# A change to a kernel

A Trainium2 kernel in Tile. Each change is traced through the code before it is run; then its result is given, and at the end why.

## The inputs

From the reference program:

~~~python
D_MODEL = 1024
BATCH = 1
SEQ = 512
DEPTH = 2
N_MIXERS = 2
N_LAYERS_A = (DEPTH + 1) // 2
N_LAYERS_B = DEPTH // 2
MLA_HEADS = 8
QK_NOPE = 128
QK_ROPE = 64
V_DIM = 128
Q_LORA = 384
KV_LORA = 256
ROPE_THETA = 10000.0
SWA_HEADS = 16
SWA_KV_HEADS = 4
SWA_HEAD_DIM = 64
WINDOW = 128
D_FF = 4 * D_MODEL
BLOCK_Q = 128
EPS = 1e-6
DEPTH_2 = 1
HEAD_DIM = 64
HEADS_PER_GROUP = 4
DILATED_GROUPS = ((128, 1), (512, 4), (2048, 16))
N_GROUPS = len(DILATED_GROUPS)
N_ATTN_HEADS = N_GROUPS * HEADS_PER_GROUP
ATTN_WIDTH = N_ATTN_HEADS * HEAD_DIM
ATTN_OUT_WIDTH = HEADS_PER_GROUP * HEAD_DIM
ROT_DIM = HEAD_DIM // 4
ROPE_THETA_2 = 500000.0
BLOCK = 128
POOL_WINDOWS = (2, 4, 8, 16)
POOL_GROUP_WIDTH = 128
POOL_WIDTH = len(POOL_WINDOWS) * POOL_GROUP_WIDTH
N_BRANCHES = 2
IN_WIDTH = 3 * ATTN_WIDTH + POOL_WIDTH + N_BRANCHES * D_MODEL
D_FF_2 = 2816
RMS_EPS = 1e-6
_drawn_inputs = setup_inputs
def setup_inputs(seed=0):
    out = dict(first_inputs(seed))
    for name, value in second_inputs(seed + 1).items():
        if name != "x":
            out[name + "_2"] = value
    return out
def setup_inputs(seed=0):
    import zlib
    import numpy as np
    out = dict(_drawn_inputs(seed))
    spreads = {}
    factors = {'g_mix': 5.706,
     'mla_g_q': 8.0,
     'mla_g_kv': 8.0,
     'swa_b_qkv': 8.0,
     'swa_sinks': 15.22,
     'swa_b_o': 8.0,
     'ffn1_norm_2': 6.457,
     'mix_norm_2': 6.213,
     'pool_scale_2': 18.306,
     'ffn2_norm_2': 25.495,
     'final_norm_2': 7.423}
    for name, (base, spread) in spreads.items():
        noise = np.random.default_rng([zlib.crc32(name.encode()), seed]).standard_normal(out[name].shape)
        drawn = base * np.exp(spread * noise) if base else spread * noise
        out[name] = __import__('jax').numpy.asarray(drawn.astype(out[name].dtype))
    for name, factor in factors.items():
        out[name] = (out[name] * factor).astype(out[name].dtype)
    return out
~~~

## The kernel

This version passes the check below. Parts that the changes do not touch are left out, as marked.

~~~python
from contextlib import ExitStack
import numpy as np
import concourse.bass as bass
import concourse.tile as tile
from concourse import mybir
from concourse._compat import with_exitstack
F32 = mybir.dt.float32
F32R = mybir.dt.float32r
I32 = mybir.dt.int32
AF = mybir.ActivationFunctionType
ALU = mybir.AluOpType
PSUM = bass.MemoryType.PSUM
T = 512
D = 1024
ND = D // 128
NB = T // 128
EPS = 1e-6
FULL = slice(0, T)
HALVES = (slice(0, T // 2), slice(T // 2, T))
# ... lines 20 to 22 left out
MLA_SCALE = 192.0 ** -0.5
POOL_WINDOWS = (2, 4, 8, 16)
RESIDUES = (1, 4, 4)
FF1_GROUPS = (8, 8, 8, 4, 4)
FF2_GROUPS = (6, 6, 6, 4)
_COLS = [
    ("b_ada", 96), ("g_mix", 16), ("g_mlp", 16), ("g_q", 3), ("g_kv", 2),
# ... lines 30 to 32 left out
_AT = {}
# ... lines 34 to 39 left out
    return t if r == 1 else t.rearrange("p (l r) -> p l r", r=r)
def _strided(t, r):
    return t if r == 1 else t.rearrange("p (r l) -> p l r", r=r)
def _tokens(t, b, r):
    if r == 1:
        return t[:, b * 128:b * 128 + 128]
    return t.rearrange("p (l r) -> p r l", r=r)[:, b]
class _Kernel:
    def __init__(self, ctx, tc, a, out, probe=None):
        self.nc, self.tc, self.a, self.out = tc.nc, tc, a, out
        self.sb = ctx.enter_context(tc.tile_pool(name="sb", bufs=1))
# ... lines 51 to 57 stand in the diff
        self.gains = {}
        self.weight_low = tc.nc.gpsimd
        self.bg = []
        self.jobs = []
    def tile(self, tag, shape=(128, T), dtype=F32, bufs=None):
        self.n += 1
        return self.sb.tile(list(shape), dtype, name=f"{tag}_{self.n}", tag=tag, bufs=bufs or self.bufs.get(tag, 1))
    def const(self, name, shape, dtype=F32):
        return self.sb.tile(list(shape), dtype, name=name, tag=name, bufs=1)
    def psum(self, tag, shape=(128, T)):
        self.n += 1
        return self.ps.tile(list(shape), F32, name=f"{tag}_{self.n}", tag=tag, bufs=2)
    def col(self, name, i=0, n=1):
        lo = _AT[name][0] + i
        return self.cols[:, lo:lo + n]
    def high(self, h, v, scale=None):
        if scale is None:
            self.nc.scalar.copy(h, v)
        else:
            self.nc.scalar.activation(h, v, AF.Copy, scale=scale)
    def low(self, l, v, h):
        self.nc.vector.tensor_tensor(out=l, in0=v, in1=h.bitcast(F32), op=ALU.subtract)
    def split(self, h, l, v):
        self.high(h, v)
        self.low(l, v, h)
    def pair(self, tag, shape=(128, T)):
        return self.tile(tag, shape, F32R), self.tile(tag, shape, F32R)
    def fpair(self, i):
        return self.pair("HA" if i < 5 else "HB")
# ... lines 87 to 95 stand in the diff
        self.high(h, w)
        self.weight_low.tensor_tensor(out=l, in0=w, in1=h.bitcast(F32), op=ALU.subtract)
        return h, l
    def weight(self, src, k, c=128):
        return self.wsplit(self.load(src, k, c), (k, c))
    def mm(self, out, lhsT, rhs, start, stop):
        self.nc.tensor.matmul(out, lhsT, rhs, start=start, stop=stop, skip_group_check=True)
    def mm3(self, out, wpair, xpair, start, stop):
        (wh, wl), (xh, xl) = wpair, xpair
        self.mm(out, wh, xh, start, False)
        self.mm(out, wh, xl, False, False)
        self.mm(out, wl, xh, False, stop)
    def product(self, out, w, xs, sl=FULL):
        n = len(xs)
        for k, (xh, xl) in enumerate(xs):
            self.mm3(out[:, sl], (w[0][:, k], w[1][:, k]), (xh[:, sl], xl[:, sl]), k == 0, k == n - 1)
    def products(self, todo, xs, halves):
        ws = [(self.weight(*src), self.psum(tag)) for src, tag in todo]
        for sl in HALVES if halves else (FULL,):
            for w, ps in ws:
                self.product(ps, w, xs, sl)
        return [ps for _, ps in ws]
    def push(self, job, first=False):
        self.jobs.insert(0 if first else len(self.jobs), job)
        return job
    def feed(self, n):
        while n and self.jobs:
            if next(self.jobs[0], None) is None:
                self.jobs.pop(0)
            else:
                n -= 1
    def until(self, job):
        while job in self.jobs:
            self.feed(1)
    def product_job(self, src, xs, done, tag="mm"):
        w = self.weight(src, len(xs))
        ps = self.psum(tag)
        for k, x in enumerate(xs):
            self.mm3(ps, (w[0][:, k], w[1][:, k]), x, k == 0, k == len(xs) - 1)
# ... lines 135 to 137 left out
    def partial_job(self, src, xs, js, update, tag="mm"):
        n = len(xs)
        for j in js:
            h, l = self.weight(src[j], n, 1024 // n)
            for c in range(8 // n):
                ps = self.psum(tag)
                cs = slice(c * 128, c * 128 + 128)
# ... lines 145 to 149 left out
    def rsqrt(self, v, n):
        nc = self.nc
        y = self.tile("nr_y", (128, 8), bufs=2)[:, :n]
        t = self.tile("nr_t", (128, 8))[:, :n]
        nc.vector.tensor_scalar(out=t.bitcast(I32), in0=v.bitcast(I32), scalar1=1, scalar2=None, op0=ALU.logical_shift_right)
        nc.vector.tensor_scalar(out=y.bitcast(I32), in0=t.bitcast(I32), scalar1=-1, scalar2=0x5F3759DF, op0=ALU.mult, op1=ALU.add)
        for _ in range(3):
            nc.vector.scalar_tensor_tensor(out=t, in0=y, scalar=-0.5, in1=y, op0=ALU.mult, op1=ALU.mult)
            nc.vector.tensor_tensor(out=t, in0=t, in1=v, op=ALU.mult)
            self.newton = nc.vector.scalar_tensor_tensor(out=y, in0=t, scalar=1.5, in1=y, op0=ALU.add, op1=ALU.mult)
        return y
    def square_sum(self, xs, sl=FULL, scale=None, tag="t1"):
# ... lines 162 to 164 left out
        for i, x in enumerate(xs):
            q = s if i == 0 else self.tile("t0")[:, :w]
            nc.scalar.activation(q, x[:, sl], AF.Square, scale=1.0 if scale is None else scale[:, i:i + 1])
            if i:
                nc.vector.tensor_tensor(out=s, in0=s, in1=q, op=ALU.add)
        return s
    def columns(self, s):
        ps = self.psum("aux")
        nb = s.shape[1] // 128
        for b in range(nb):
            self.mm(ps[:, b:b + 1], s[:, b * 128:b * 128 + 128], self.ones, True, True)
        return ps[:, :nb]
    def rms(self, sums, n):
        w = sums.shape[1]
        v = self.tile("nr_v", (128, 8))[:, :w]
        self.nc.vector.tensor_scalar(out=v, in0=sums, scalar1=1.0 / n, scalar2=EPS, op0=ALU.mult, op1=ALU.add)
        return self.rsqrt(v, w)
    def norm(self, xs, n, sl=FULL):
        return self.rms(self.columns(self.square_sum(xs, sl)), n)
    def spread(self, r, nb, rows=128):
        ps = self.psum("aux")
        for b in range(nb):
            self.nc.tensor.transpose(ps[:rows, b * 128:(b + 1) * 128], r[:, b:b + 1].to_broadcast([128, rows]), self.ident)
        return ps[:rows, :nb * 128]
# ... lines 189 to 218 stand in the diff
        return self.mod[layer][:, j:j + 1]
    def modulated(self, i, layer, which, rsb, out, sl=FULL):
        nc = self.nc
        key = layer, which, i
        if key not in self.gains:
            g = self.tile("G", (128, 1), bufs=10)
            gname = "g_mix" if which == 1 else "g_mlp"
            nc.vector.scalar_tensor_tensor(
                out=g, in0=self.mods(layer, f"sc{which}", i), scalar=1.0, in1=self.col(gname, layer * 8 + i),
                op0=ALU.add, op1=ALU.mult,
            )
            self.gains[key] = g
        sh = self.mods(layer, f"sh{which}", i)
        t = self.tile("t2")[:, :sl.stop - sl.start]
# ... lines 233 to 235 left out
        nc.vector.scalar_tensor_tensor(out=l, in0=t, scalar=sh, in1=h.bitcast(F32), op0=ALU.add, op1=ALU.subtract)
    def gained(self, i, gain, out, sl=FULL):
        h, l, x = out[0][:, sl], out[1][:, sl], self.x[i][:, sl]
        self.high(h, x, scale=gain)
        self.nc.vector.scalar_tensor_tensor(out=l, in0=x, scalar=gain, in1=h.bitcast(F32), op0=ALU.mult, op1=ALU.subtract)
    def mod_norm(self, layer, which):
        hs = []
        def step(sl):
            if not hs:
                hs.extend(self.fpair(i) for i in range(ND))
            rsb = self.spread(self.norm(self.x, D, sl), 2)
            for i in range(ND):
                self.modulated(i, layer, which, rsb, hs[i], sl)
        return hs, step
    def setup(self):
# ... lines 251 to 253 left out
        self.cond = self.tile("cond", (128, D))
        nc.sync.dma_start(self.cond, a["c"].partition_broadcast(128))
# ... lines 256 to 266 left out
        self.ada_ws = []
        self.bg = [(0, j + i) for i in range(8) for j in (8, 0)]
        self.ada_ahead(2)
        self.ident = self.const("ident", (128, 128))
        nc.sync.dma_start(self.ident, a["ident"])
        self.pos = self.tile("M3", (128, T // 2), I32)
        for h, sl in enumerate(HALVES):
            nc.sync.dma_start(self.pos[h * 64:h * 64 + 64], a["positions"][sl].partition_broadcast(64))
        self.mask = self.const("mask", (128, T))
    def rope_tables(self):
        nc = self.nc
        g = nc.vector
        ang, k, t = (self.tile("M3", (128, T // 2)) for _ in range(3))
        g.tensor_copy(ang, self.pos)
        g.tensor_scalar(out=ang, in0=ang, scalar1=self.col("inv_freq"), scalar2=None, op0=ALU.mult)
        magic = 1.5 * 2.0 ** 23
        two_pi = 2.0 * np.pi
        c1 = 6.28125
        c2 = float(np.float32(np.round((two_pi - c1) * 2 ** 21) / 2 ** 21))
        c3 = float(np.float32(two_pi - c1 - c2))
        g.tensor_scalar(out=k, in0=ang, scalar1=1.0 / two_pi, scalar2=magic, op0=ALU.mult, op1=ALU.add)
        r = ang
        for c in (c1, c2, c3):
            g.tensor_scalar(out=t, in0=k, scalar1=magic, scalar2=-c, op0=ALU.subtract, op1=ALU.mult)
            g.tensor_tensor(out=r, in0=r, in1=t, op=ALU.add)
        pi = float(np.nextafter(np.float32(np.pi), np.float32(0)))
        def wrap(v, sign):
            g.tensor_scalar(out=t, in0=v, scalar1=sign * pi, scalar2=-sign * two_pi, op0=ALU.is_gt if sign > 0 else ALU.is_lt, op1=ALU.mult)
            g.tensor_tensor(out=v, in0=v, in1=t, op=ALU.add)
        wrap(r, 1)
        wrap(r, -1)
        q = k
        g.tensor_scalar(out=q, in0=r, scalar1=float(np.pi / 2), scalar2=None, op0=ALU.add)
        wrap(q, 1)
        for v in (r, q):
            g.tensor_scalar(out=v, in0=v, scalar1=pi, scalar2=-pi, op0=ALU.min, op1=ALU.max)
        self.cos, self.sin = self.tile("tab"), self.tile("tab")
        for out, v, scale in ((self.sin, r, self.col("sin_sign")[0:64]), (self.cos, q, 1.0)):
            for h, sl in enumerate(HALVES):
                rows = slice(h * 64, h * 64 + 64)
# ... lines 307 to 320 stand in the diff
            self.high(t[own], v[own])
            self.low(t[other], v[own], t[own])
        return t0, t1
    def heads(self, v, tag, r=1):
        h, l = self.pair(tag)
        s = _natural(v, r)
        self.high(_strided(h, r), s)
        self.low(_strided(l, r), s, _strided(h, r))
        return h, l
    def scores(self, out, q, k, e, qs, ks):
        rows = slice(e * 64, e * 64 + 64)
        (qh, ql), (kh, kl) = q, k
        self.mm(out, qh[rows, qs], kh[rows, ks], True, False)
        self.mm(out, qh[rows, qs], kl[rows, ks], False, False)
        self.mm(out, ql[rows, qs], kh[rows, ks], False, True)
    def mla(self):
        nc, a = self.nc, self.a
        r = self.norm(self.x, D)
# ... lines 339 to 394 stand in the diff
            self.split(h, l, ps)
            return h, l
        def gated(n, ps, sl):
            self.add(n, ps[:, sl], sl, self.mods(0, "gt1", n))
        o = []
        ws, qr, vs, parts = {}, {}, {}, {}
        def turned(p):
            w = self.weight(a["mla_uqr"][p], 3)
            ps = self.psum("mm")
            for k in range(3):
                self.mm3(ps, (w[0][:, k], w[1][:, k]), cq[k], k == 0, k == 2)
# ... lines 406 to 416 stand in the diff
                    ps = self.psum("mm", (128, 2, 256))
# ... lines 418 to 424 stand in the diff
                vs[p].append((vh[:, b % 2], vl[:, b % 2]))
                if b % 2:
                    self.split(vh, vl, ps)
# ... lines 428 to 436 stand in the diff
                self.mm3(ps, (h[:, k, cs], l[:, k, cs]), x, k == 0, k == len(xs) - 1)
# ... lines 438 to 491 stand in the diff
            self.mm(ps[:, :n], qn[0][:, qs], kn[0][:, :n], True, False)
            self.mm(ps[:, :n], qn[0][:, qs], kn[1][:, :n], False, False)
            self.mm(ps[:, :n], qn[1][:, qs], kn[0][:, :n], False, False)
            self.mm(ps[:, :n], qr[:, qs], krp[0][:, :n], False, False)
            self.mm(ps[:, :n], qr[:, qs], krp[1][:, :n], False, True)
            s, m = self.tile("t1"), nm[:, i:i + 1]
            nc.vector.tensor_tensor_reduce(
                out=s[:, :n], in0=ps[:, :n], in1=self.mask[:, 384 - i * 128:512], scale=scales[:, i:i + 1],
# ... lines 500 to 526 stand in the diff
        rb = self.tile("t2")
        nc.scalar.copy(rb, self.spread(rw, NB))
        ops = self.psum("acc")
        for j in range(NB):
            n = T - j * 128
            at = (0, 0, 0, 384)[j]
            ph, pl = parts[(0, 1, 2, 1)[j]]
            self.mm3(ops[:, j * 128:], v[j], (ph[:, at:at + n], pl[:, at:at + n]), j == 0, j == NB - 1)
        nc.vector.tensor_tensor(out=rb, in0=ops, in1=rb, op=ALU.mult)
        h, l = self.pair("M1")
        self.split(h, l, rb)
        return h, l
    def partial(self, src, xs, js, update):
        n = len(xs)
        for j in js:
            h, l = self.weight(src[j], n, 1024 // n)
            for c in range(8 // n):
                ps = self.psum("acc")
                cs = slice(c * 128, c * 128 + 128)
                self.product(ps, (h[:, :, cs], l[:, :, cs]), xs)
                update(j * (8 // n) + c, ps, FULL)
    def tail(self, src, xs, update, after):
        self.weight_low = self.nc.vector
        ws = []
        k = len(xs)
        for j in range(k):
            if j < 3:
                h, l = self.weight(src[j], k, 1024 // k)
                ws += [(h[:, :, c:c + 128], l[:, :, c:c + 128]) for c in range(0, 1024 // k, 128)]
            else:
                w = self.load(src[j], 4, 256)
                for c in range(2):
                    h, l = self.tile("ph", (128, 4, 128), F32R), self.tile("pl", (128, 4, 128), F32R)
                    self.split(h, l, w[:, :, c * 128:c * 128 + 128])
                    ws.append((h, l))
        for sl in HALVES:
            for n in range(ND):
                ps = self.psum("acc")
                self.product(ps, ws[n], xs, sl)
                update(n, ps, sl)
            after(sl)
    def add(self, n, y, sl, gate):
        x = self.x[n][:, sl]
        self.nc.vector.scalar_tensor_tensor(out=x, in0=y, scalar=gate, in1=x, op0=ALU.mult, op1=ALU.add)
    def mlp(self, layer, hs, after):
# ... lines 572 to 575 left out
            r = self.tile("t0")
# ... lines 577 to 580 left out
        def gated(n, ps, sl):
            self.add(n, ps[:, sl], sl, self.mods(layer, "gt2", n))
        k = 0
        for g, n in enumerate(FF1_GROUPS):
            src = [(a["ff1"][layer * 32 + k + j], ND) for j in range(n)]
            if g == 0:
                for ps in self.products(list(zip(src[:3], ("mm", "mm", "s"))), hs, True):
                    mid(ps)
                src = src[3:]
# ... lines 590 to 592 left out
            last = g == len(FF1_GROUPS) - 1
            xs, src = mids[k:k + n], a[f"ff2_{layer}_{g}"]
# ... lines 595 to 606 left out
    def swa(self, hs):
# ... lines 608 to 621 left out
        def gated(n, ps, sl):
# ... lines 623 to 625 left out
        for _ in self.value_job(hs, a["swa_v"], 1, None, rows[:, 0:256], "M4", v):
# ... lines 627 to 637 left out
        def scores(c, e):
            hd = c // 4 * 8 + e * 4 + c % 4
            bias = self.tile("tab", (128, 256))
            nc.sync.dma_start(bias, a["alibi"][hd])
            nm, rw = (self.tile(t, (128, NB), bufs=4) for t in ("nm", "rw"))
            ps_ = self.band_scores(qs[c], ks[c // 4], e, bias, 0.125, nsink[:, hd:hd + 1], (nm, rw), "M2" if e else "P")
            se = self.tile("se", (128, NB), bufs=2)
            nc.scalar.activation(se, nm, AF.Exp, bias=sink[:, hd:hd + 1])
            nc.vector.tensor_tensor(out=rw, in0=rw, in1=se, op=ALU.add)
            nc.vector.reciprocal(rw, rw)
            return ps_, rw
        o = []
        with self.tc.manual_schedule(engines={mybir.EngineType.PE}):
            job = query(1)
            head = scores(0, 0)
            self.feed(2)
            for n in range(16):
                c, e = n // 2, n % 2
                p, rw = head
                pts = self.band_turned(p)
                self.feed(1)
                if n < 15:
                    if e:
                        self.until(job)
                        if c < 6:
                            job = query(c + 2)
                    head = scores(c + e, 1 - e)
                ops = self.band_values(pts, v, c // 4 * 2 + e)
                if e == 0:
                    of = self.tile("rb")
                r = self.tile("t2")[0:64]
# ... lines 669 to 677 left out
        hs, after = self.mod_norm(1, 2)
        self.tail(a["swa_o"][6:8], o[6:], gated, after)
        return hs
    def value_job(self, hs, src, res, rs, bias, tag, v, ptag="mm"):
        nc = self.nc
        ws = [self.weight(src[i], 4, 256) for i in range(2)]
        ps = [self.psum(ptag, (128, 2, 256)) for _ in range(2)]
# ... lines 685 to 702 left out
    def band_scores(self, q, k, e, bias, scale, first, stats, tag, width=256):
        nc = self.nc
        nm, rw = stats
        tiles = [
            (self.psum("s", (128, 2, width)), self.tile(tag, (128, 2, width)), self.tile("t1", (128, 2, width))) for _ in range(2)
        ]
        for i in (0, 2, 1, 3):
# ... lines 710 to 712 left out
            lo = max((i + 1) * 128 - width, 0)
# ... lines 714 to 717 left out
            with self.tc.high_priority(20):
# ... lines 719 to 722 left out
                nc.scalar.activation(
                    p[:, i % 2, width - n:], s[:, i % 2, width - n:], AF.Exp, scale=-1.0, bias=nm[:, i:i + 1],
                    accum_out=rw[:, i:i + 1],
                )
        return [tiles[i // 2][1][:, i % 2] for i in range(NB)]
    def weighted(self, out, v, j, kv, p, start, stop):
        cs = slice(kv * 64, kv * 64 + 64)
# ... lines 730 to 732 left out
    def band_turned(self, ps_):
        nc = self.nc
        pts = []
        for jj in range(2):
            pt = self.psum("aux", (128, 2, 256))
# ... lines 738 to 757 left out
    def block_turned(self, ps_):
        pt = self.psum("aux", (128, NB, 128))
# ... lines 760 to 769 left out
    def ffn_first(self):
# ... lines 771 to 774 left out
        hs, rb = [], []
        def step(sl):
            if not hs:
                hs.extend(self.fpair(i) for i in range(ND))
                rb.append(self.tile("rb"))
# ... lines 780 to 795 left out
    def gained_norm(self, gname, columns=None):
        hs, rb = [], []
        def step(sl):
            if not hs:
                hs.extend(self.fpair(i) for i in range(ND))
                rb.append(self.tile("rb"))
# ... lines 802 to 808 left out
    def ffn(self, hs, rb, which, after):
        nc, a = self.nc, self.a
        self.weight_low = nc.vector
        rb = rb[0]
# ... lines 813 to 816 left out
        for g, n in enumerate(FF2_GROUPS):
            for j in range(k, k + n):
                src = [(a[f"{which}_w1"][j], ND), (a[f"{which}_w3"][j], ND)]
# ... lines 820 to 826 left out
                t, u = self.tile("t0"), self.tile("t1")
# ... lines 828 to 833 left out
            last = g == len(FF2_GROUPS) - 1
            xs, src = mids[k:k + n], a[f"{which}_w2_{g}"]
# ... lines 836 to 844 left out
    def mix_norm(self):
        nc = self.nc
        r = self.const("r_mix", (128, 8))
        hs, rb, norm = self.gained_norm("mix_norm", r)
# ... lines 849 to 856 left out
    def mixer(self, hs, r, rb):
        nc, a = self.nc, self.a
        rb = rb[0]
        self.weight_low = nc.vector
        first = self.products([((a[f"mix_{n}"][c], ND), t) for n, c, t in (("k", 0, "mm"), ("k", 1, "mm"), ("q", 0, "s"))], hs, True)
        cos, sin = self.tile("tab"), self.tile("tab")
        for t, src in ((cos, a["cos2"]), (sin, a["sin2"])):
# ... lines 864 to 870 left out
        ks, vs, qs, jobs = {}, {g: [] for g in range(3)}, {}, {}
        tags = ("M1", "M2", "M1")
        stats = [[self.tile(f"st{g}{w}", (128, NB, 4)) for w in "ml"] for g in range(3)]
        def turned(ps, tag, g):
            t = self.tile("t0")
            self.rotate(t, ps, cos, sin)
            return self.heads(t, tag, RESIDUES[g])
# ... lines 878 to 881 left out
        def values(g, ptag="mm"):
            at = 0 if RESIDUES[g] == 1 else 4
            job = self.value_job(hs, a["mix_v"][2 * g:2 * g + 2], RESIDUES[g], lambda b: r[:, at + b:at + b + 1], None, tags[g], vs[g], ptag)
            jobs["v", g] = self.push(job)
# ... lines 886 to 892 left out
        def scores(n):
            g, c, e = n // 4, n // 2 % 2, n % 2
            need("k", g, c)
            need("q", g, c)
            st = [s[:, :, 2 * c + e] for s in stats[g]]
            bias = masks[:, 0:256] if g == 0 else masks[:, 128 + 128 * g:256 + 128 * g]
            return self.band_scores(qs[g, c], ks[g, c], e, bias, 0.125, 3e38, st, "P", 128 if g else 256)
# ... lines 900 to 905 left out
        with self.tc.manual_schedule(engines={mybir.EngineType.PE}):
# ... lines 907 to 921 left out
            head = scores(0)
            self.feed(2)
            for n in range(12):
                g, c, e = n // 4, n // 2 % 2, n % 2
                pts = self.block_turned(head) if g else self.band_turned(head)
                self.feed(2)
                if n < 11:
                    head = scores(n + 1)
                need("v", g)
                ops = self.block_values(pts, vs[g], 2 * c + e) if g else self.band_values(pts, vs[g], 2 * c + e)
                if e == 0:
                    og.append(self.tile("M3"))
# ... lines 934 to 970 left out
        hs, rb, after = self.gained_norm("ffn2_norm")
        self.tail(a["mix_out"][4:8], merged[4:], plain, after)
        return hs, rb
    def combine(self, og, stats):
        nc = self.nc
        sel = self.tile("tv", (4, 2, 128), F32R)
        t = self.tile("t0", (4, 2, 128))
# ... lines 978 to 980 left out
        for g, res in enumerate(RESIDUES):
            self.feed(1)
            pair = []
# ... lines 984 to 987 left out
                w = self.tile("M1")[0:4]
# ... lines 989 to 991 left out
        mn, z = self.tile("M1")[0:4], self.tile("M1")[0:4]
# ... lines 993 to 1003 left out
        parts = []
# ... lines 1005 to 1026 left out
    def pools(self, hs, rb, out, last):
        nc, a = self.nc, self.a
        parts = {}
        def means(g, ps):
            win = POOL_WINDOWS[g]
            p = self.tile("t0")
            nc.vector.tensor_tensor(out=p, in0=ps, in1=rb, op=ALU.mult)
            cur, step = p, 1
            while step < win:
                nxt = self.tile(f"t{1 + (step.bit_length() - 1) % 2}")
# ... lines 1037 to 1045 left out
            parts[g] = self.tile("ph", (128, T), F32R), self.tile("pl", (128, T), F32R)
# ... lines 1047 to 1060 left out
        ps = self.psum("mm")
# ... lines 1062 to 1068 left out
            y = self.tile("M1", (128, 2, T // 2))
# ... lines 1070 to 1074 left out
    def run(self):
# ... lines 1076 to 1078 left out
        hs1, after = self.mod_norm(1, 1)
# ... lines 1080 to 1083 left out
        hs1, rb, after = self.ffn_first()
        self.mlp(1, hs, after)
        hs, r, rb2, after = self.mix_norm()
# ... lines 1087 to 1094 left out
def _pack(w, c):
    k, n = w.shape
    return np.ascontiguousarray(w.reshape(k // 128, 128, n // c, c).transpose(2, 1, 0, 3))
def _quarters(w):
    return np.concatenate([_pack(w[:512], 256), _pack(w[512:], 256)])
def _halves(w):
    return np.ascontiguousarray(w.reshape(2, 4, 128, 256).transpose(0, 2, 1, 3))
def _lay(x, c, positions, w_ada, b_ada, g_mix, g_mlp, mla_w_dq, mla_g_q, mla_w_uq, mla_w_dkv,
         mla_g_kv, mla_w_ukv, mla_w_o, swa_w_qkv, swa_b_qkv, swa_sinks, swa_w_o, swa_b_o, w_ff1,
# ... lines 1104 to 1108 left out
    a["xT"] = np.ascontiguousarray(x[0].T.reshape(ND, 128, T))
    a["positions"] = np.ascontiguousarray(positions.reshape(T))
    a["c"] = np.ascontiguousarray(c[0])
    a["w_ada"] = np.ascontiguousarray(w_ada.transpose(0, 2, 1)).reshape(96, 128, D)
    inv_freq = (10000.0 ** (-np.arange(32) / 32.0)).astype(f)
    heads = np.arange(16).reshape(2, 2, 4).transpose(0, 2, 1).reshape(16)
    vec = {
        "b_ada": b_ada, "g_mix": g_mix, "g_mlp": g_mlp, "g_q": mla_g_q,
        "g_kv": mla_g_kv, "b_q": swa_b_qkv[0, :1024].reshape(16, 64)[heads], "b_k": swa_b_qkv[0, 1024:1280], "b_o": swa_b_o, "g_final": g_final,
        "ffn1_norm": ffn1_norm_2, "mix_norm": mix_norm_2, "ffn2_norm": ffn2_norm_2, "final_norm": final_norm_2,
        "pool_scale": pool_scale_2, "inv_freq": np.tile(inv_freq, 4),
        "sin_sign": np.tile(np.repeat(np.array([-1, 1], f), 32), 2),
    }
    a["cols"] = np.ascontiguousarray(np.concatenate([vec[n].reshape(w, 128) for n, w in _COLS]).T)
    a["rows"] = np.concatenate([swa_b_qkv[0, 1280:1536], swa_sinks[0]])
    dkv = mla_w_dkv[0]
    w = np.concatenate([mla_w_dq[0], dkv, dkv[:, 256:]], axis=1)
    a["mla_in"] = np.ascontiguousarray(w.reshape(ND, 128, 1, 768))
    uq = mla_w_uq[0].reshape(384, 4, 2, 192)
    a["mla_uqn"] = _pack(uq[..., :128].reshape(384, 1024), 256)
# ... lines 1129 to 1135 stand in the diff
    a["swa_v"] = _halves(qkv[:, 1280:])
    w = swa_w_o[0].reshape(16, 64, D)[heads]
    a["swa_o"] = np.concatenate([_pack(p, 512) for p in w.reshape(4, 256, D)])
    a["ff1"] = np.concatenate([_pack(w_ff1[l], 128) for l in range(2)])
    for l in range(2):
        k = 0
        for g, m in enumerate(FF1_GROUPS):
            a[f"ff2_{l}_{g}"] = _pack(w_ff2[l, k * 128:(k + m) * 128], 256 if m == 4 else 128)
            k += m
    for n, w1, w3, w2 in (("ffn1", ffn1_w1_2, ffn1_w3_2, ffn1_w2_2), ("ffn2", ffn2_w1_2, ffn2_w3_2, ffn2_w2_2)):
        a[f"{n}_w1"] = _pack(w1[0], 128)
        a[f"{n}_w3"] = _pack(w3[0], 128)
        k = 0
        for g, m in enumerate(FF2_GROUPS):
            a[f"{n}_w2_{g}"] = _pack(w2[0, k * 128:(k + m) * 128], 256 if m == 4 else 128)
            k += m
    win = w_in_2[0]
    turn = np.concatenate([np.arange(0, 8), np.arange(16, 40), np.arange(8, 16), np.arange(40, 64)])
    q, k = (win[:, o:o + 768].reshape(D, 12, 64)[:, :, turn].reshape(D, 768) for o in (0, 768))
    a["mix_q"], a["mix_k"] = _pack(q, 128), _pack(k, 128)
    a["mix_v"] = np.concatenate([_halves(win[:, o:o + 256]) for o in range(1536, 2304, 256)])
    a["pool_in"] = _pack(win[:, 2304:2816], 128)
    gates = win[:, 2816:].reshape(D, 2, 8, 128).transpose(0, 2, 1, 3)
    a["gates"] = _pack(gates.reshape(D, 2048), 128)
    a["branches"] = np.concatenate([_pack(w_branch_attn_2[0], 128), _pack(w_branch_pool_2[0], 128)], axis=2)
    a["pool_w"] = np.ascontiguousarray(pool_w_2[0].reshape(4, 128, 1, 128))
    a["mix_out"] = _quarters(w_out_2[0])
    a["ident"] = np.eye(128, dtype=f)
    i, j = np.arange(128)[:, None], np.arange(128)[None]
    tri = np.where(j <= i, 0.0, -BIG).astype(f)
    a["mask_mla"] = np.concatenate([np.zeros((128, 384), f), tri], axis=1)
# ... lines 1167 to 1171 left out
    same = (i % 4 == j % 4) & (j <= i)
    a["mask_mix"] = np.concatenate([np.where(m, 0.0, -BIG) for m in (keep, j <= i, same)], axis=1).astype(f)
    inv = (500000.0 ** (-np.arange(0, 16, 2) / 16.0)).astype(f)
    ang = (np.arange(T, dtype=f)[None] * inv[:, None]).astype(f)
    cos, sin = np.ones((2, 64, T), f), np.zeros((2, 64, T), f)
# ... lines 1177 to 1199 left out
~~~

## The check

Each version is built for the chip and then run in the instruction-level simulator with its race detector on. The run must end, and the outputs must be finite and agree with the reference within bounds. A version can fail by a data race, a semaphore race, a deadlock, NaN or inf, wrong values, a read of memory that it has not written, or a refusal by the build. The simulator fills memory that was never written with NaN and refuses most reads of bytes that still belong to an earlier tile. Tile gives a tile its slot at its first write; tiles of one tag take their slots in the order in which the code first writes them, while other ready work may be reordered; a deadlock over slots is found when the kernel is built.

## Change 1, to the kernel above

~~~diff
--- before.py
+++ after.py
@@ -51,7 +51,7 @@
         self.ps = ctx.enter_context(tc.tile_pool(name="ps", bufs=1, space=PSUM))
         self.probe = probe or (lambda name, tiles: None)
         self.bufs = {
-            "x": 8, "HA": 10, "HB": 6, "M1": 8, "M2": 8, "M3": 6, "M4": 6, "raw": 3, "ada": 2, "wh": 3, "wl": 3,
+            "x": 8, "HA": 10, "HB": 6, "M1": 8, "M2": 8, "M3": 6, "M4": 6, "raw": 4, "ada": 2, "wh": 3, "wl": 3,
             "t0": 2, "t1": 2, "t2": 2, "P": 3, "ph": 3, "pl": 3, "qs": 4, "tab": 2, "rb": 2,
         }
         self.n = 0
@@ -87,9 +87,9 @@
     def mpair(self, i):
         return self.pair(("M1", "M1", "M1", "M1", "M2", "M2", "M2", "M2", "M3", "M3", "M3", "M4", "M4", "M4")[i % 14])
     def load(self, src, k, c):
-        w = self.tile("raw", (128, 1024))[:, :k * c].rearrange("p (k c) -> p k c", c=c)
-        self.nc.sync.dma_start(w, src)
-        return w
+        w = self.tile("raw", (128, 1024))[:, :k * c]
+        self.nc.sync.dma_start(w if len(src.shape) == 2 else w.rearrange("p (k c) -> p k c", c=c), src)
+        return w.rearrange("p (k c) -> p k c", c=c)
     def wsplit(self, w, shape):
         k, c = shape
         h, l = (self.tile(tag, (128, 1024), F32R)[:, :k * c].rearrange("p (k c) -> p k c", c=c) for tag in ("wh", "wl"))
@@ -189,30 +189,38 @@
     def ada_load(self, layer, j, tags=None):
         src = self.a["w_ada"][layer * 48 + j]
         if tags is None:
-            w = self.tile("ada", (128, D))
+            w = self.tile("raw", (128, D))
             self.nc.sync.dma_start(w, src)
             return layer, j, [w]
         ws = [self.tile(tag) for tag in tags]
         for k, w in enumerate(ws):
             self.nc.sync.dma_start(w, src[:, k * T:k * T + T])
         return layer, j, ws
-    def ada_sum(self, layer, j, ws):
+    def ada_sum(self, layer, j, ws, shared=0):
+        nc = self.nc
         m = self.mod[layer][:, j:j + 1]
-        start = self.col("b_ada", layer * 48 + j)
+        b = self.col("b_ada", layer * 48 + j)
+        start = b
         at = 0
-        for w in ws:
+        for w in ws[:len(ws) - shared]:
             n = w.shape[1]
-            self.nc.vector.tensor_tensor_reduce(
+            nc.vector.tensor_tensor_reduce(
                 out=w, in0=w, in1=self.cond[:, at:at + n], scale=1.0, scalar=start, op0=ALU.mult, op1=ALU.add, accum_out=m
             )
             start = m
             at += n
+        if shared:
+            w = ws[-1]
+            part = self.tile("part", (128, 1), bufs=4)
+            nc.gpsimd.tensor_tensor(out=w, in0=w, in1=self.cond[:, at:], op=ALU.mult)
+            nc.scalar.activation(w, w, AF.Copy, accum_out=part)
+            nc.vector.tensor_tensor(out=m, in0=start, in1=part, op=ALU.add)
     def ada_ahead(self, n):
         for _ in range(n):
             self.ada_ws.append(self.ada_load(*self.bg.pop(0), ("M1", "M1") if len(self.bg) % 2 else ("M2", "M2")))
-    def step_ada(self, n=1):
+    def step_ada(self, n=1, shared=0):
         for _ in range(min(n, len(self.bg))):
-            self.ada_sum(*self.ada_load(*self.bg.pop(0)))
+            self.ada_sum(*self.ada_load(*self.bg.pop(0)), shared)
     def mods(self, layer, what, i):
         j = i + 8 * ("sh1", "sc1", "gt1", "sh2", "sc2", "gt2").index(what)
         assert (layer, j) not in self.bg
@@ -307,14 +315,15 @@
                 for lo in (0, 64):
                     to = slice(lo, lo + 64)
                     nc.scalar.activation(out[to, sl], v[rows], AF.Sin, scale=scale)
-    def rotate(self, out, v, cos, sin):
-        nc = self.nc
+    def rotate(self, out, v, cos, sin, engine=None):
+        nc = self.nc
+        engine = engine or nc.vector
         sw = self.tile("t1")
         for lo, hi in ((0, 32), (32, 0), (64, 96), (96, 64)):
             nc.scalar.copy(sw[lo:lo + 32], v[hi:hi + 32])
-        nc.vector.tensor_tensor(out=out, in0=v, in1=cos, op=ALU.mult)
-        nc.vector.tensor_tensor(out=sw, in0=sw, in1=sin, op=ALU.mult)
-        nc.vector.tensor_tensor(out=out, in0=out, in1=sw, op=ALU.add)
+        engine.tensor_tensor(out=out, in0=v, in1=cos, op=ALU.mult)
+        engine.tensor_tensor(out=sw, in0=sw, in1=sin, op=ALU.mult)
+        engine.tensor_tensor(out=out, in0=out, in1=sw, op=ALU.add)
     def stacked(self, v):
         t0, t1 = self.pair("qs")
         for t, own, other in ((t0, slice(0, 64), slice(64, 128)), (t1, slice(64, 128), slice(0, 64))):
@@ -339,56 +348,62 @@
         rsb = self.tile("P")
         nc.scalar.copy(rsb, self.spread(r, NB))
         outs = [self.psum(t) for t in ("mm", "mm", "s", "s", "acc", "acc")]
-        for w in self.ada_ws[:2]:
-            self.ada_sum(*w)
         newton = self.newton
+        self.ada_sum(*self.ada_ws[0])
+        with self.tc.issue_after(newton.ins):
+            self.ada_sum(*self.ada_ws[1])
         for i in range(ND):
             wh, wl = self.weight(a["mla_in"][i], 1, 768)
-            if i == 1:
-                self.rope_tables()
             if i < ND - 1:
                 self.ada_ahead(2)
                 with self.tc.issue_after(newton.ins):
-                    for w in self.ada_ws[-2:]:
-                        self.ada_sum(*w)
+                    for e, w in enumerate(self.ada_ws[-2:]):
+                        self.ada_sum(*w, e)
             xp = self.fpair(i)
             self.modulated(i, 0, 1, rsb, xp)
+            if i == 6:
+                with self.tc.issue_after(newton.ins):
+                    self.rope_tables()
             for n in range(6):
                 s = slice(n * 128, n * 128 + 128)
-                self.mm3(outs[n], (wh[:, 0, s], wl[:, 0, s]), xp, i == 0, i == ND - 1)
+                product = self.mm3(outs[n], (wh[:, 0, s], wl[:, 0, s]), xp, i == 0, i == ND - 1)
         nc.sync.dma_start(self.mask, a["mask_mla"])
         self.weight_low = nc.vector
         self.bg = [(0, 16 + i) for i in range(8)] + [(0, j + i) for i in range(8) for j in (32, 24)] + [(0, 40 + i) for i in range(8)]
         self.bg += [(1, j) for j in range(48)]
-        def squares(ps):
-            s = self.tile("t1")
+        def squares(ps, tag):
+            s = self.tile(tag)
             for i, p in enumerate(ps):
                 q = s if i == 0 else self.tile("t0")
                 nc.scalar.activation(q, p, AF.Square)
                 if i:
                     nc.vector.tensor_tensor(out=s, in0=s, in1=q, op=ALU.add)
-            return self.rms(self.columns(s), 128 * len(ps))
-        kv_rb = self.tile("rb")
-        nc.scalar.copy(kv_rb, self.spread(squares(outs[3:5]), NB))
+            return s
         cq = []
         for i, p in enumerate(outs[0:3]):
             h, l = self.pair("HA")
             g = self.col("g_q", i)
             self.high(h, p, scale=g)
-            nc.vector.scalar_tensor_tensor(out=l, in0=p, scalar=g, in1=h.bitcast(F32), op0=ALU.mult, op1=ALU.subtract)
+            last = nc.vector.scalar_tensor_tensor(out=l, in0=p, scalar=g, in1=h.bitcast(F32), op0=ALU.mult, op1=ALU.subtract)
             cq.append((h, l))
         q_rs = self.const("q_rs", (128, NB))
-        nc.vector.tensor_scalar(out=q_rs, in0=squares(outs[0:3]), scalar1=-MLA_SCALE, scalar2=None, op0=ALU.mult)
-        ckv = []
-        for i, p in enumerate(outs[3:5]):
-            t = self.tile("t0")
-            nc.vector.scalar_tensor_tensor(out=t, in0=p, scalar=self.col("g_kv", i), in1=kv_rb, op0=ALU.mult, op1=ALU.mult)
-            ckv.append(self.pair("HA"))
-            self.split(*ckv[-1], t)
-        kr = self.tile("t0")
-        self.rotate(kr, outs[5], self.cos, self.sin)
+        q_sum = squares(outs[0:3], "rb")
+        kr = self.tile("t2")
+        nc.scalar.copy(kr, outs[5])
+        self.rotate(kr, kr, self.cos, self.sin, nc.gpsimd)
         krp = self.pair("M3")
         self.split(*krp, kr)
+        ckv = []
+        def latents(last):
+            kv_rb = self.tile("rb")
+            with self.tc.issue_after(last.ins):
+                s = self.rms(self.columns(squares(outs[3:5], "t1")), 256)
+            nc.scalar.copy(kv_rb, self.spread(s, NB))
+            for i, p in enumerate(outs[3:5]):
+                t = self.tile("t0")
+                nc.vector.scalar_tensor_tensor(out=t, in0=p, scalar=self.col("g_kv", i), in1=kv_rb, op0=ALU.mult, op1=ALU.mult)
+                ckv.append(self.pair("HA"))
+                self.split(*ckv[-1], t)
         self.probe("cq", [cq[i][0] for i in range(3)])
         def split(ps, tag):
             h, l = self.pair(tag)
@@ -406,11 +421,10 @@
                 if k == 2:
                     t = self.tile("t0")
                     nc.scalar.copy(t, ps)
-                    self.rotate(t, t, self.cos, self.sin)
+                    self.rotate(t, t, self.cos, self.sin, nc.gpsimd)
                     qr[p] = self.stacked(t)
                 yield True
         def values(p):
-            ws[p] = [None, self.weight(a["mla_ukv"][p], 2, 512)]
             vs[p] = []
             for b in range(NB):
                 if b % 2 == 0:
@@ -418,7 +432,7 @@
                     vh, vl = self.pair("M4" if p % 2 else "M3", (128, 2, 256))
                 tok = slice(b * 128, b * 128 + 128)
                 for k, (ch, cl) in enumerate(ckv):
-                    wh, wl = (w[:, k, 256:512] for w in ws[p][1])
+                    wh, wl = (w[:, k, 256:512] for w in ws[p, 1])
                     self.mm(ps[:, b % 2], ch[:, tok], wh, k == 0, False)
                     self.mm(ps[:, b % 2], ch[:, tok], wl, False, False)
                     self.mm(ps[:, b % 2], cl[:, tok], wh, False, k == 1)
@@ -428,9 +442,9 @@
                 yield True
         def part(n, i, xs):
             p, e = n // 2, n % 2
-            if ws[p][i] is None:
-                ws[p][i] = self.weight(a["mla_uqn"][p], 3, 256)
-            h, l = ws[p][i]
+            if e == 0:
+                ws[p, i] = self.weight(a["mla_ukv"][p], 2, 512) if i else self.weight(a["mla_uqn"][p], 3, 256)
+            h, l = ws[p, i]
             cs = slice(e * 128, e * 128 + 128)
             ps = self.psum("mm")
             for k, x in enumerate(xs):
@@ -438,54 +452,66 @@
                 if k == len(xs) - 1:
                     parts[n, i] = split(ps, "HB")
                 yield True
-        def scores(n, fill):
-            return self.mla_scores(parts.pop((n, 0)), qr[n // 2][n % 2], parts.pop((n, 1)), krp, q_rs, n % 2, fill)
-        def front(p):
-            self.push(turned(p))
-            self.push(values(p))
-        def all_of(job):
-            for _ in job:
-                pass
+        def scores(n):
+            return self.mla_scores(parts.pop((n, 0)), qr[n // 2][n % 2], parts.pop((n, 1)), krp, q_rs, n % 2, heads)
+        def keys_and_queries(n, i):
+            if n < 8:
+                for _ in part(n, i, (cq, ckv)[i]):
+                    pass
+        heads, pts = [], []
         with self.tc.manual_schedule(engines={mybir.EngineType.PE}):
-            front(0)
+            self.push(turned(0))
+            self.feed(3)
+            keys_and_queries(0, 0)
+            latents(last)
+            keys_and_queries(1, 0)
+            self.push(turned(1))
+            self.feed(3)
+            with self.tc.issue_after(self.newton.ins):
+                s = self.rms(self.columns(q_sum), 384)
+                nc.vector.tensor_scalar(out=q_rs, in0=s, scalar1=-MLA_SCALE, scalar2=None, op0=ALU.mult)
+            keys_and_queries(0, 1)
+            self.push(values(0))
             self.feed(4)
-            all_of(part(0, 0, cq))
-            all_of(part(0, 1, ckv))
-            self.feed(1)
-            head = scores(0, 1)
-            self.feed(9)
+            for _ in scores(0):
+                self.feed(1)
+            keys_and_queries(1, 1)
             for n in range(8):
                 p, e = n // 2, n % 2
-                self.step_ada(3)
-                fills = (0, 1, 1, 2) if n < 2 else (1, 2, 2, 7 - e) if n < 6 else (1, 1, 2, 4)
-                def keys_and_queries(i):
-                    if n < 7:
-                        all_of(part(n + 1, i, (cq, ckv)[i]))
-                pts = self.mla_turned(head[0], "M2" if e else None, keys_and_queries)
+                self.step_ada(3, 1)
+                nxt = scores(n + 1) if n < 7 else iter(())
+                turn = self.mla_turned(heads[n][0], "M2" if e else None, pts)
+                next(nxt, None)
+                next(nxt, None)
+                next(turn)
+                if e == 0 and 0 < p < 3:
+                    self.push(turned(p + 1))
+                next(nxt, None)
+                next(turn)
+                keys_and_queries(n + 2, 0)
+                next(nxt, None)
+                next(turn)
+                keys_and_queries(n + 2, 1)
                 if e == 0 and p < 3:
-                    front(p + 1)
-                if e == 0 and p:
+                    self.push(values(p + 1))
+                if e and p in (1, 2):
                     self.push(self.partial_job(a["mla_o"][2 * p - 2:2 * p], o[2 * p - 2:2 * p], range(2), gated, "acc"))
-                self.feed(fills[0])
+                if e == 0 or p == 0:
+                    self.feed(2)
                 cs = slice(e * 128, e * 128 + 128)
-                o.append(self.mla_values(pts, head[1], [(vh[:, cs], vl[:, cs]) for vh, vl in vs[p]]))
-                if n < 7:
-                    self.feed(fills[1])
-                    head = scores(n + 1, fills[2])
-                    self.feed(fills[3])
-            self.feed(1000)
+                o.append(self.mla_values(pts[n], heads[n][1], [(vh[:, cs], vl[:, cs]) for vh, vl in vs[p]]))
+                self.feed(1000)
         hs, after = self.mod_norm(0, 2)
-        self.tail(a["mla_o"][6:8], o[-2:], gated, after)
+        self.tail(a["mla_o"][4:8], o[-4:], gated, after)
         return hs
-    def mla_scores(self, qn, qr, kn, krp, scales, e, fill):
+    def mla_scores(self, qn, qr, kn, krp, scales, e, out):
         nc = self.nc
         nm = self.tile("nm", (128, NB), bufs=4)
         rw = self.tile("rw", (128, NB), bufs=4)
         t = [self.tile(tag) for tag in (("M2", "M2", "M4") if e else ("P", "P", "P"))]
         ps_ = [t[0][:, :128], t[1], t[0][:, 128:], t[2]]
+        out.append((ps_, rw))
         for i in range(NB):
-            if i == 2:
-                self.feed(fill)
             n = (i + 1) * 128
             qs = slice(i * 128, i * 128 + 128)
             ps = self.psum("s")
@@ -500,27 +526,28 @@
                 scalar=3e38, op0=ALU.add, op1=ALU.min, accum_out=m,
             )
             nc.scalar.activation(ps_[i][:, :n], s[:, :n], AF.Exp, scale=-1.0, bias=m, accum_out=rw[:, i:i + 1])
-        return ps_, rw
-    def mla_turned(self, ps_, parts_tag, between):
+            yield
+    def mla_turned(self, ps_, parts_tag, out):
         nc = self.nc
         parts = [
             (self.tile(parts_tag or "ph", (128, n), F32R), self.tile(parts_tag or "pl", (128, n), F32R))
             for n in (512, 512, 256)
         ]
-        for i, p in enumerate(ps_):
-            if i == 3:
-                between(0)
+        out.append(parts)
+        for blocks, to in (
+            (((0, 0), (1, 0), (1, 1)), ((0, 0, 256), (1, 0, 128))),
+            (((2, 0), (2, 1), (2, 2)), ((0, 256, 128), (1, 128, 128), (2, 0, 128))),
+            (((3, 0), (3, 1), (3, 3), (3, 2)), ((0, 384, 128), (1, 256, 256), (2, 128, 128))),
+        ):
             pt = self.psum("aux", (128, 4, 128))
-            order = (0, 1, 3, 2) if i == 3 else range(i + 1)
-            for at, j in enumerate(order):
-                nc.tensor.transpose(pt[:, at], p[:, j * 128:(j + 1) * 128], self.ident)
+            for at, (i, j) in enumerate(blocks):
+                nc.tensor.transpose(pt[:, at], ps_[i][:, j * 128:(j + 1) * 128], self.ident)
             pt = pt.rearrange("p a b -> p (a b)")
-            lo = (0, 128, 384, 512) if i == 3 else (0, 128, 256, 384)
-            for m in range(min(i + 1, 3)):
-                to = slice((i - m) * 128, (i - m) * 128 + lo[m + 1] - lo[m])
-                self.split(parts[m][0][:, to], parts[m][1][:, to], pt[:, lo[m]:lo[m + 1]])
-        between(1)
-        return parts
+            lo = 0
+            for m, at, n in to:
+                self.split(parts[m][0][:, at:at + n], parts[m][1][:, at:at + n], pt[:, lo:lo + n])
+                lo += n
+            yield
     def mla_values(self, parts, rw, v):
         nc = self.nc
         nc.vector.reciprocal(rw, rw)
@@ -1129,7 +1156,9 @@
     a["mla_uqr"] = _pack(uq[..., 128:].reshape(384, 512), 128)
     ukv = mla_w_ukv[0].reshape(256, 4, 2, 2, 128).transpose(0, 1, 3, 2, 4)
     a["mla_ukv"] = _pack(ukv.reshape(256, 2048), 512)
-    a["mla_o"] = np.concatenate([_pack(w, 512) for w in mla_w_o[0].reshape(4, 256, D)])
+    w = mla_w_o[0]
+    a["mla_o"] = [_pack(w[:256], 512), _pack(w[256:512], 512), _pack(w[512:], 256)]
+    a["mla_o"] = np.concatenate([p.reshape(-1, 128, 1024) for p in a["mla_o"]])
     qkv = swa_w_qkv[0]
     a["swa_q"] = _pack(qkv[:, :1024].reshape(D, 16, 64)[:, heads].reshape(D, 1024), 128)
     a["swa_k"] = _pack(qkv[:, 1024:1280], 128)
~~~

### Trace

1. The diff, in order.
   - `bufs`: "raw" goes from 3 to 4.
   - `load`: a 2-D source is copied flat, and the view is reshaped afterwards.
   - `ada_load`: uses tag "raw" in place of "ada".
   - `ada_sum`: gains `shared`, a product on `nc.gpsimd`, a Copy with `accum_out=part`, and an add on vector.
   - `step_ada`: passes `shared`.
   - `rotate`: takes an engine.
   - `mla` head: the second of the first two ada sums moves under `issue_after`, `rope_tables` moves to i == 6, the squares and latents are reordered, and `kr` goes to tag "t2".
   - `values`/`part`: `ws` is keyed `[p, i]`.
   - Loop: scores and transposes become generators, heads are prepared two ahead (HB, wh/wl, qs, M1, M2, M3, M4, P, PSUM mm/s/acc/aux), partial jobs run only for p 1 and 2, and the tail takes four heads.
   - `mla_turned`: three banks replace four.
   - `_lay`: `mla_o` gets a new packing.

2. Space. "raw" grows by one 4 KiB slot. The printed user of the two 4 KiB "ada" slots is gone, and "part" is 4 small slots. Any remaining use of "ada" would be on left-out lines. The printed lines show a net decrease.

3. `mla_o`. `_pack(w[:256], 512)` has shape (2,128,2,512) and becomes 2 rows of (128,1024). The second pack does the same. `_pack(w[512:], 256)` has shape (4,128,4,256) and becomes 4 rows. The total is 8. The partial job with p=1 reads rows 0:2 with o[0:2] as k=2, c=512, and p=2 reads rows 2:4 with o[2:4]. The tail reads rows 4:8 with k=4, c=256. `load` sees shape (128,1024), copies k*c = 1024 flat and views it as (k c). The bytes match each packing. `mla_in[i]` is (128,1,768), so it still takes the 3-D path.

4. Tail with k=4. For j 0..2, `weight(src[j], 4, 256)` gives 3 wh/wl slots and 6 column blocks. j=3 gives two from ph/pl (bufs 3). That makes eight, which equals ND. `ws[n][0][:, k]` runs over k 0..3 against 4 xs.

5. `ada_sum`. With two halves and shared=1, `ws[:1]` reduces into m from b, and then `w = ws[-1]`, at=512, `cond[:, 512:]` is 512 wide. The final add is m + part. With one raw tile and shared=1, `ws[:0]` is empty, start stays b, at=0 and cond is 1024 wide. The result is b + part, and m is never read unwritten. The gpsimd operands are all SBUF. The Trainium skill's GPSIMD page bars only PSUM. The Copy writes w over itself element by element, and its accumulator output sums along the free dim, as the activation tables page says. This is correct.

6. Is any modulation read before its sum? bg starts with 16 entries: two go in setup and two for each of i=0..6, so all 16 are gone. The sum of pair i+1 is traced at trip i, before `modulated(i+1)`. Later, `step_ada(3, 1)` eight times takes 24 entries: gt1 (16..23) by n=2, and sh2/sc2 by n=7. gt1 is first used at n=3, and `mod_norm(0, 2)` comes after. Closed.

7. `rotate` on gpsimd. For outs[5], `nc.scalar.copy(kr, outs[5])` first moves it to SBUF. For turned, `t` is already SBUF. cos, sin and sw are SBUF as well. In-place out=in0 is elementwise, and the copies into sw read v before the overwrite, an order that Tile tracks as WAR. cos and sin are written at i == 6, before this read.

8. Could `issue_after` close a cycle? The edges run from later-traced vector work to `newton` or `last`. `newton` needs only the norm, and `last` needs the input products, whose operands need ada sums delayed behind `newton` but not behind `last`. In the q_sum block, `self.newton` is the latents' step, traced before. q_sum holds one "rb" and kv_rb the other, and no third rb is first written before q_sum is read. Closed.

9. PSUM at the hand-over. outs occupy mm, mm, s, s, acc, acc. turned(0) needs outs[0], whose readers (cq and squares) are traced before and need no later PE work. `columns` and `spread` use aux. outs[3] and outs[4] are freed in `latents`, before the scores need both s slots and before acc is needed. outs[5] is freed by the copy to kr.

10. Job order. `feed(3)` runs turned(0)'s three yields, and qr[0] is set before the third. The next feed pops the spent generator without spending a count and runs turned(1). values(0) is pushed after part(0,1) set `ws[0, 1]`, and `feed(4)` finishes it.

11. HB has 3 pairs. (0,0), (1,0) and (0,1) fill them. scores(0) completes and frees two, and (1,1) takes one. At n=0, (2,0) takes the last free pair while scores(1) has its fourth step pending. That step then frees two, and (2,1) follows. A middle trip n=3 repeats this: scores(4) holds two, (5,0) takes the third, the fourth step runs, and then (5,1) goes in. At n=6 and 7, n+2 ≥ 8 allocates nothing. No cycle on the PE order.

12. wh/wl has 3 slots. At n=2, ws[2,0] and ws[2,1] are live and turned(2) takes the third. At n=3, parts (5,0) and (5,1) finish both before the partial job loads. At n=4 the same happens with ws[3,*] and turned(3). values(p+1) reuses ws[p+1,1], set just before the push. Three suffice.

13. Other tags.
   - M1: after n=3, o0..o3 fill 8, and `feed(1000)` at that trip's end consumes o0 and o1 before o4. At n=5 o2 and o3 go before o6. The tail holds o4..o7.
   - M2: an odd head holds 2 plus parts 6, which is 8. The next odd head comes one trip later, after values freed the parts.
   - P: the even head's three are all transposed one trip before the next even scores.
   - M4: vs[1] has 4 and the odd head 1. vs[3] starts at n=4, after vs[1]'s last use at n=3.
   - M3: krp 2 plus vs 4, once the rope temporaries are released. vs[2] comes at n=2, after vs[0]'s last use at n=1.
   - qs: qr[2] is written at n=2, and qr[0] was last read by scores(1) at n=0.

14. Raw slots. A trip's 3 ada tiles wait for gpsimd and scalar work that depends only on DMA, cond and "part". The following weight loads therefore cannot be blocked by a later PE instruction.

15. Transposes. Bank 1 holds (0,0),(1,0),(1,1): part 0 gets 0..256 and part 1 gets 0..128. Bank 2 fills part 0 at 256, part 1 at 128 and part 2 at 0. Bank 3 holds (3,0),(3,1),(3,3),(3,2): part 0 at 384, part 1 at 256 for 256, and part 2 at 128. `mla_values` reads j=3 from parts[1] at 384, which is (3,3). Every column read is written.

16. Generators. `scores(n+1)` pops parts made one trip earlier. heads[n+1] is appended at its first next, and pts[n] at the first `next(turn)`. There are four nexts for four blocks and three for three banks. qr[2] is ready at n=2's end and read from n=3, and qr[3] at n=4's end, read from n=5.

17. No fault was found. The riskiest accesses are the HB pair taken by (n+2, 0) while scores(n+1) is unfinished, closed by `next(nxt, None)` standing before `keys_and_queries(n + 2, 1)`, and M1's exact fit of 8, closed by `self.feed(1000)` at each trip's end. The forecast is a pass. The residual risk lies in left-out lines and in whether the builder accepts Copy with an accumulator.

Verdict before the run: it passes the check (chance of passing: 87 in 100).

### Result

The version passed the check.

## Why change 1 passed

A near version deadlocked:

~~~text
DeadlockException: Deadlock detected!
Tile mm_144_590 (needed by I-591, InstMatmult from kernel.py::102) is waiting for a slot of tag 'mm' of pool 'ps' (bufs=2); all of that tag's slots are held by mm_29_152, mm_30_153.
Tile wh_188_757 (needed by I-759, InstTensorCopy from kernel.py::75) is waiting for a slot of tag 'wh' of pool 'sb' (bufs=3); all of that tag's slots are held by wh_142_586, wh_150_618, wh_173_696.
Tile tab_1204_5844 (needed by I-5845, InstDMACopy from kernel.py::667) is waiting for a slot of tag 'tab' of pool 'sb' (bufs=2); all of that tag's slots are held by tab_122_494, tab_123_495.
[cut]
~~~

From that version to this one:

~~~diff
--- before.py
+++ after.py
@@ -372,6 +372,6 @@
         self.bg = [(0, 16 + i) for i in range(8)] + [(0, j + i) for i in range(8) for j in (32, 24)] + [(0, 40 + i) for i in range(8)]
         self.bg += [(1, j) for j in range(48)]
-        def squares(ps):
-            s = self.tile("t1")
+        def squares(ps, tag):
+            s = self.tile(tag)
             for i, p in enumerate(ps):
                 q = s if i == 0 else self.tile("t0")
@@ -379,5 +379,5 @@
                 if i:
                     nc.vector.tensor_tensor(out=s, in0=s, in1=q, op=ALU.add)
-            return self.rms(self.columns(s), 128 * len(ps))
+            return s
         cq = []
         for i, p in enumerate(outs[0:3]):
@@ -388,4 +388,5 @@
             cq.append((h, l))
         q_rs = self.const("q_rs", (128, NB))
+        q_sum = squares(outs[0:3], "rb")
         kr = self.tile("t2")
         nc.scalar.copy(kr, outs[5])
@@ -397,5 +398,5 @@
             kv_rb = self.tile("rb")
             with self.tc.issue_after(last.ins):
-                s = squares(outs[3:5])
+                s = self.rms(self.columns(squares(outs[3:5], "t1")), 256)
             nc.scalar.copy(kv_rb, self.spread(s, NB))
             for i, p in enumerate(outs[3:5]):
@@ -468,5 +469,5 @@
             self.feed(3)
             with self.tc.issue_after(self.newton.ins):
-                s = squares(outs[0:3])
+                s = self.rms(self.columns(q_sum), 384)
                 nc.vector.tensor_scalar(out=q_rs, in0=s, scalar1=-MLA_SCALE, scalar2=None, op0=ALU.mult)
             keys_and_queries(0, 1)
~~~

The tightest point is the release of the PSUM tiles `outs[0]` and `outs[1]`, which hold both "mm" slots. `turned(0)` needs an "mm" slot for its first matmul. In this version their last reader, `q_sum = squares(outs[0:3], "rb")`, is written before the manual PE block. It needs no later PE result, so it can finish and free both slots.

The near version had `s = squares(outs[0:3])` after `turned(0)`, the first parts and `turned(1)`. Its `s` had tag "t1" and its `q` tag "t0". Tiles of one tag are first written in code order (a stated rule of the check), so these come after `turned(0)`'s `t` and the `sw` of `rotate`. Those need the very matmul that waits for "mm", which closes the cycle.

The message shows an InstMatmult waiting for mm_144 while mm_29 and mm_30 hold the tag, likely `outs[0]` and `outs[1]`. The wh and tab waits are likely downstream.

Only `columns(q_sum)`, the `rms` and the scaling into `q_rs` stay late. `columns` reads an SBUF tile in one of two "rb" slots, and none of the three holds an "mm" slot; `kv_rb` takes the other.

On a chip. No chip run of this version is shown, and a pass in the simulator leaves that open.

The trace in hindsight. The forecast was right. Step 9 decided it: cq and squares are traced before `turned(0)` and "need no later PE work". Step 8 closed the "rb" side, with `q_sum` and `kv_rb` in two slots. Step 9 did not name the first-write order of "t0" and "t1", which turns a late `squares` into a cycle. Step 17 ranked HB and M1 highest, although the near version broke on "mm". Recounts agree: three HB pairs, three wh slots, M1 and M2 at exactly eight, eight `mla_o` rows. The result settles the doubt in step 17 about Copy with an accumulator, as far as build and simulator go. Step 2 rested partly on left-out lines for other uses of "ada".

To carry over. When a PSUM tile's last reader moves relative to work that needs the same PSUM tag, and no other slot of the tag can come free, check that the reader comes first in code or does not depend on that work. Check also that its scratch tags are not queued behind tiles whose first write needs that PSUM slot.
